# A change to a kernel

A Trainium2 kernel in raw Bass. Each change is traced through the code before it is run; then its result is given, and at the end why.

## The inputs

From the reference program:

~~~python
D_MODEL = 1024
BATCH = 1
SEQ = 256
DEPTH = 2
HEAD_DIM = 64
N_MIX_HEADS = D_MODEL // HEAD_DIM
A_Q_HEADS = N_MIX_HEADS // 2
A_KV_HEADS = 2
B_Q_HEADS = N_MIX_HEADS - A_Q_HEADS
B_KV_HEADS = 2
MIX_WIDTH = (A_Q_HEADS + B_Q_HEADS) * HEAD_DIM
QA_W = A_Q_HEADS * HEAD_DIM
KVA_W = A_KV_HEADS * HEAD_DIM
QB_W = B_Q_HEADS * HEAD_DIM
KVB_W = B_KV_HEADS * HEAD_DIM
IN_WIDTH = QA_W + 2 * KVA_W + QB_W + 2 * KVB_W
SPLITS = [QA_W, QA_W + KVA_W, QA_W + 2 * KVA_W, QA_W + 2 * KVA_W + QB_W,
          QA_W + 2 * KVA_W + QB_W + KVB_W]
BLOCK = 128
WINDOW = 128
GRID_W = 64
ROPE_THETA = 10000.0
ROPE_FREQS = HEAD_DIM // 4
PEER_HEADS = 8
PEER_NKEYS = 128
PEER_EXPERTS = PEER_NKEYS * PEER_NKEYS
PEER_DKEY = 256
PEER_TOPK = 16
PEER_CHUNK = 128
DEEPNORM_ALPHA = (2.0 * DEPTH) ** 0.25
DEEPNORM_BETA = (8.0 * DEPTH) ** -0.25
LN_EPS = 1e-5
RMS_EPS = 1e-6
NEG_INF = -1e30
DEPTH_2 = 1
MEM_LEN = 256
CONV_WIDTH = D_MODEL // 2
CONV_K = 3
ATT_HEADS = 8
KV_GROUPS = 2
def setup_inputs(seed=0):
    out = dict(first_inputs(seed))
    for name, value in second_inputs(seed + 1).items():
        if name != "x":
            out[name + "_2"] = value
    return out
def setup_inputs(seed=0):
    import zlib
    import numpy as np
    out = dict(_drawn_inputs(seed))
    spreads = {}
    factors = {'qn_g': 8.0,
     'kn_g': 7.188,
     'sink': 8.0,
     'gn_a_g': 3.714,
     'gn_b_g': 5.013,
     'pe_kc_2': 7.963}
    for name, (base, spread) in spreads.items():
        noise = np.random.default_rng([zlib.crc32(name.encode()), seed]).standard_normal(out[name].shape)
        drawn = base * np.exp(spread * noise) if base else spread * noise
        out[name] = __import__('jax').numpy.asarray(drawn.astype(out[name].dtype))
    for name, factor in factors.items():
        out[name] = (out[name] * factor).astype(out[name].dtype)
    return out
~~~

## The kernel

This version passes the check below. Parts that the changes do not touch are left out, as marked.

~~~python
import math
import numpy as np
import concourse.bass as bass
from concourse import mybir
from contextlib import ExitStack
P = 128
D = 1024
S = 256
DEPTH = 2
KB = D // P
TT = S // P
HD = 64
# ... lines 13 to 27 left out
FF = 2816
NFB = FF // P
# ... lines 30 to 37 left out
def build(nc, A, out):
# ... lines 39 to 42 left out
    with ctx:
# ... lines 44 to 125 left out
        chunk_free = [sem(f"chunk_free{s}") for s in (0, 1)]
# ... lines 127 to 196 left out
        dve_lows_done = sem("dve_lows_done")
# ... lines 198 to 261 left out
        ffT = region(0, NFB, S)
# ... lines 263 to 279 left out
        def _(sp):
            def stream(src, n):
                with sp.Fori(0, n // 2) as i:
                    for s in (0, 1):
                        sp.wait_ge(chunk_free[s], 2)
                        sp.sem_inc(chunk_free[s], -2)
                        sp.dma_start(ring[:, s, :], src(2 * i + s)).then_inc(chunk_in[s], 16)
            def load(src, s):
                sp.wait_ge(chunk_free[s], 2)
                sp.sem_inc(chunk_free[s], -2)
# ... lines 290 to 297 left out
            for s in (0, 1):
                sp.sem_inc(chunk_free[s], 2)
            gain(0, A["ln_in_g"], A["ln_in_b"])
            for l in range(DEPTH):
# ... lines 302 to 332 left out
                def load_u(c, s):
                    sp.wait_ge(chunk_free[s], 2)
                    sp.sem_inc(chunk_free[s], -2)
                    sp.dma_start(ring[:, s, :], A["peer_u"][l, c]).then_inc(chunk_in[s], 16)
                def load_v(c, s):
                    sp.wait_ge(chunk_free[s], 2)
                    sp.sem_inc(chunk_free[s], -2)
# ... lines 340 to 378 left out
            sp.wait_ge(arena_free, 1)
            sp.sem_inc(arena_free, -1)
            sp.dma_start(gains2[:, 0, :], A["norm_mix_pre_2"].partition_broadcast(P)).then_inc(mixgain_in, 16)
            load(A["w_in_2"][1], 1)
            for i, (dst, src) in enumerate((
                    (causal[:, :, :], A["c_causal"]), (cmpbias[:, :, :], A["c_cmpbias"]),
                    (cmpmask[:, :, :], A["c_cmpmask"]), (hmask[:, :], A["c_hmask"]),
                    (peT[:, :, :], A["pe_2"]), (convw[:, :, :], A["conv_2"]),
                    (w2k[:, :, :, :], A["w2_2"]), (invf[:, :], A["c_invf"].partition_broadcast(P)))):
                sp.dma_start(dst, src).then_inc(tables_in, 16)
            sp.dma_start(pos_f[:, :].bitcast(I32), A["pos_2"]).then_inc(tables_in, 16)
            stream(lambda c: A["w_in_2"][2 + c], N_CONV + N_PROJ2 - 2)
            gain(0, A["norm_attn_out_2"])
            stream(lambda c: A["w1_2"][c], 8)
            gain(1, A["norm_mix_post_2"], block2=True)
            for c in range(2):
                load(A["w_out_2"][c], c)
            sp.wait_ge(mem_free, 1)
            sp.sem_inc(mem_free, -1)
            for c in range(N_KV):
                sp.dma_start(kxT[:, 2 * c:2 * c + 2, :], kvs[0, c].rearrange("p (b n) -> p b n", b=2)
                             ).then_inc(kv_in, 16)
                sp.dma_start(vx[:, :, CW * c:CW * (c + 1)], kvs[1, c].rearrange("p (t n) -> p t n", t=TT)
                             ).then_inc(kv_in, 16)
            stream(lambda c: A["w_out_2"][2 + c], 2)
            gain(0, A["norm_x_pre_2"])
            stream(lambda c: A["w_q_x_2"][c], 4)
            gain(0, A["norm_x_post_2"])
            stream(lambda c: A["w_o_x_2"][c], 4)
            gain(1, A["norm_ffn_pre_2"], block2=True)
            stream(lambda c: A["w_gate_up_2"][c], NFB)
            gain(0, A["norm_ffn_post_2"])
            stream(lambda c: A["w_down_2"][c], NFB // 2 - 1)
            sp.wait_ge(chunk_free[0], 2)
            sp.sem_inc(chunk_free[0], -2)
            sp.dma_start(ring[:, 0, :], A["w_down_2"][NFB // 2 - 1]).then_inc(chunk_in[0], 16)
            for t in range(TT):
                for c in range(2):
                    sp.wait_ge(out_ready, 1)
                    sp.sem_inc(out_ready, -1)
                    cols = slice(512 * c, 512 * c + 512)
                    sp.dma_start(out[0, t * P:(t + 1) * P, cols], h[:, t, cols]).then_inc(out_done, 16)
            sp.wait_ge(out_done, 16 * 2 * TT)
        @block.gpsimd
        def _(pool):
            def own(ins):
                ins.then_inc(pool_own, 1)
                pool.wait_ge(pool_own, 1)
                pool.sem_inc(pool_own, -1)
            own(pool.memset(mhalf[:, :], -0.5))
            own(pool.memset(ones[:, :], 1.0))
            own(pool.memset(ident[:, :], 0.0))
            own(pool.memset(identa[:, :], 0.0))
            for m, v in ((ident, 1.0), (identa, ALPHA)):
                own(pool.affine_select(out=m[:, :], in_=m[:, :], compare_op=ALU.not_equal, fill=v,
                                       base=0, pattern=[[-1, P]], channel_multiplier=1))
            own(pool.iota(iota[:, :], pattern=[[1, P]], base=0, channel_multiplier=0,
                          allow_small_or_imprecise_dtypes=True))
            own(pool.iota(iota16[:, :], pattern=[[1, TOPK]], base=0, channel_multiplier=0,
                          allow_small_or_imprecise_dtypes=True))
            pool.sem_inc(consts_dve, 1)
            pool.sem_inc(consts_pe, 1)
            def power(n, at=0):
                pool.wait_ge(var_ready, 1)
                pool.sem_inc(var_ready, -1)
                pool.tensor_tensor(rstd[:, at:at + n], ve[:, at:at + n], mhalf[:, :].to_broadcast([P, n]),
                                   ALU.pow).then_inc(rstd_ready, 1)
            def powers_of_rows():
                for t in range(TT):
                    power(1, t)
                pool.wait_ge(rows_done, 1)
                pool.sem_inc(rows_done, -1)
            power(TT)
            def low(s, q, parts=3):
                pool.wait_ge(high_ready[q], 1)
                pool.sem_inc(high_ready[q], -1)
                part = pool.tensor_tensor(wl[:, q, :], ring[:, s, q * QW:(q + 1) * QW],
                                          wh[:, q, :].bitcast(F32), SUB)
                if q < parts - 1:
                    part.then_inc(parts_ready[q], 1)
# ... lines 459 to 465 stand in the diff
            def low_parts(n, parts=3):
                with pool.Fori(0, n // 2):
                    for s in (0, 1):
                        chunk(s, parts)
            def low_rest(n, parts=3):
                chunk(1, parts)
                with pool.Fori(0, n // 2 - 1):
                    for s in (0, 1):
                        chunk(s, parts)
            for l in range(DEPTH):
                if l:
                    low(0, 2)
                    low_rest(N_IN - 2)
                else:
                    low_parts(N_IN - 2)
                if l == 0:
                    pool.wait_ge(memvar_ready, 1)
                    pool.sem_inc(memvar_ready, -1)
                    pool.tensor_tensor(rstdm[:, :], rstdm[:, :], mhalf[:, :].to_broadcast([P, TT]),
                                       ALU.pow).then_inc(memrstd_ready, 1)
                low_parts(2)
                pool.wait_ge(qsc_ready, 1)
                pool.sem_inc(qsc_ready, -1)
                pool.wait_ge(rope_in, 16)
                pool.sem_inc(rope_in, -16)
                for k in (0, 1):
                    g = qsc[:, k * HD:(k + 1) * HD]
                    pool.tensor_tensor(ropeG[:, 2 * k, :, :], ropeA[:, 0, :, :],
                                       g.unsqueeze(1).to_broadcast([P, TT, HD]), MUL)
                    pairs = lambda x: x.rearrange("p (a b f) -> p a b f", a=2, b=2)
                    for t in range(TT):
                        for b in range(2):
                            pool.tensor_tensor(pairs(ropeG[:, 2 * k + 1, t, :])[:, :, b, :],
                                               pairs(ropeA[:, 1, t, :])[:, :, b, :], pairs(g)[:, :, 1 - b, :], MUL)
                own(pool.engine_nop())
                for q in (0, 1):
                    pool.wait_ge(high_ready[q], 1)
                    pool.sem_inc(high_ready[q], -1)
                    pool.tensor_tensor(wl[:, q, :], ring[:, 0, q * QW:(q + 1) * QW],
                                       wh[:, q, :].bitcast(F32), SUB).then_inc(parts_ready[0] if q == 0 else pool_own, 1)
                pool.wait_ge(pool_own, 1)
                pool.sem_inc(pool_own, -1)
                pool.sem_inc(parts_ready[1], 1)
                pool.sem_inc(chunk_free[0], 1)
                pool.wait_ge(var_ready, 1)
                pool.sem_inc(var_ready, -1)
                own(pool.tensor_tensor(rstd2[:, :], ve2[:, :], mhalf[:, :].to_broadcast([P, 20]), ALU.pow))
                heads = lambda x: x.rearrange("p (h d) -> p h d", d=HD)
                for t in range(TT):
                    x, y = heads(proj[:, t, 0:640]), heads(qkr[:, t, :])
                    t1, t2 = heads(tmp2[:, 0, 0:640]), heads(tmp2[:, 1, 0:640])
                    for k, hs in enumerate((slice(0, 8), slice(8, 10))):
                        n = hs.stop - hs.start
                        pool.tensor_tensor(t1[:, hs, :], x[:, hs, :],
                                           ropeG[:, 2 * k, t, :].unsqueeze(1).to_broadcast([P, n, HD]), MUL)
                        xs = x[:, hs, :].rearrange("p h (a b f) -> p h a b f", a=2, b=2)
                        ts = t2[:, hs, :].rearrange("p h (a b f) -> p h a b f", a=2, b=2)
                        sn = pairs(ropeG[:, 2 * k + 1, t, :])
                        for b in range(2):
                            pool.tensor_tensor(ts[:, :, :, b, :], xs[:, :, :, 1 - b, :],
                                               sn[:, :, b, :].unsqueeze(1).to_broadcast([P, n, 2, 16]), MUL)
                    own(pool.engine_nop())
                    own(pool.tensor_tensor(y, t1, t2, ADD))
                    own(pool.tensor_tensor(y, y, rstd2[:, 10 * t:10 * t + 10].unsqueeze(2)
                                           .to_broadcast([P, 10, HD]), MUL))
                pool.sem_inc(rotated_ready, 1)
                def kv_lows(s, q0):
                    for q in (q0, q0 + 1):
                        pool.wait_ge(high_ready[q], 1)
                        pool.sem_inc(high_ready[q], -1)
                        part = pool.tensor_tensor(wl[:, q, :], ring[:, s, q * QW:(q + 1) * QW],
                                                  wh[:, q, :].bitcast(F32), SUB)
                        if q < 3:
                            part.then_inc(parts_ready[q], 1)
                        else:
                            own(part)
                            pool.sem_inc(parts_ready[3], 1)
                            pool.sem_inc(chunk_free[s], 2)
                kv_lows(1, 0)
                pool.wait_ge(kv_begun, 1)
                pool.sem_inc(kv_begun, -1)
                kv_lows(1, 2)
                kv_lows(0, 0)
                power(16)
                kv_lows(0, 2)
                kv_lows(1, 0)
                power(4, 16)
                power(4, 24)
                kv_lows(1, 2)
                power(4, 20)
                low(0, 0)
                power(4, 28)
                low(0, 1)
                low(0, 2)
                low_rest(N_O)
                powers_of_rows()
                for q in range(4):
                    low(0, q, 4)
                low_rest(N_WQ, 4)
                pool.sem_inc(pool_lows_done, 1)
                with pool.Fori(0, N_ROUTE // 2):
                    for s in (0, 1):
                        for q in (0, 2):
                            pool.wait_ge(high_ready[q], 1)
                            pool.sem_inc(high_ready[q], -1)
                            pool.tensor_tensor(wl[:, q, :], ring[:, s, q * QW:(q + 1) * QW],
                                               wh[:, q, :].bitcast(F32), SUB).then_inc(
                                                   parts_ready[q] if q == 0 else pool_own, 1)
                        pool.wait_ge(pool_own, 1)
                        pool.sem_inc(pool_own, -1)
                        pool.sem_inc(parts_ready[2], 1)
                        pool.sem_inc(chunk_free[s], 1)
                pool.sem_inc(pool_lows_done, 1)
                pool.wait_ge(dve_lows_done, 1)
                pool.sem_inc(dve_lows_done, -1)
                powers_of_rows()
                low(0, 0)
                low(0, 1)
            low(0, 2)
            power(TT)
            low_rest(N_CONV + N_PROJ2)
            chunk(0)
            low(1, 0)
            low(1, 1)
            power(1)
            power(1, 1)
            low(0, 0)
            low(0, 1)
            low(1, 2)
            low(0, 2)
            chunk(1)
            powers_of_rows()
            low(0, 0)
            low(0, 1)
            low(0, 2)
            power(TT)
            low_rest(4)
            low_parts(4)
            powers_of_rows()
            low(0, 0)
# ... lines 606 to 612 stand in the diff
            power(1, 1)
        @block.tensor
        def _(pe):
            def evacuated():
                for s in (0, 1):
                    pe.wait_ge(slot_free[s], 1)
            def transposes(s, full, pairs):
                pe.wait_ge(slot_free[s], 1)
                pe.sem_inc(slot_free[s], -1)
                for dst, src in pairs:
                    n = src.shape[0]
                    last = pe.transpose(dst, src, ident[0:n, 0:n])
                last.then_inc(full[s], 1)
            def spin(n):
                for _ in range(n):
                    pe.matmul(PS[:, 0, :], xh[:, 0, P:S], xh[:, 1:5, P:S], start=True, stop=True)
            def to_xT(src, idle=0, mid=0, halves=True, between=0, last=0):
                if idle:
                    pe.wait_ge(slot_free[0], 1)
                    spin(idle)
                def spin_on_weights(n):
                    for _ in range(n):
                        pe.matmul(PS[:, 0, :], wh[:, 0, 0:P], wh[:, 0, :], start=True, stop=True)
                for t in range(TT):
                    if t:
                        pe.wait_ge(highs_in, 1)
                        pe.sem_inc(highs_in, -1)
                        pe.wait_ge(slot_free[0], 1)
                        spin_on_weights(mid)
                    pe.wait_ge(slot_free[2 + t], 1)
                    pe.sem_inc(slot_free[2 + t], -1)
                    for i in (0, 1):
                        if t and i:
                            spin_on_weights(between)
                        if halves or i == 0:
                            pe.wait_ge(src_ready, 1)
                            pe.sem_inc(src_ready, -1)
                        for k in range(4 * i, 4 * i + 4):
                            turn = pe.transpose(ps2(2 + t)[:, k * P:(k + 1) * P], src[:, t, k * P:(k + 1) * P],
                                                ident[:, :])
                        turn.then_inc(act_full[2 + t], 1)
                spin_on_weights(last)
            def xh_in(t, i):
                pe.wait_ge(xh_half[t][i], 1)
                pe.sem_inc(xh_half[t][i], -1)
            def xl_in(i):
                for t in range(TT):
                    if i == 0:
                        pe.wait_ge(xl_half[t], 1)
                        pe.sem_inc(xl_half[t], -1)
                    else:
                        pe.wait_ge(slot_free[2 + t], 1)
            def first_rows(full):
                pe.wait_ge(slot_free[0], 1)
                pe.sem_inc(slot_free[0], -1)
                for t in range(TT):
                    for q in range(4):
                        if q % 2 == 0:
                            xh_in(t, q // 2)
                        for k in range(2):
                            pe.matmul(PS[:, t, 0:CW], xh[:, 2 * q + k, t * P:(t + 1) * P],
                                      wh[:, q, k * CW:(k + 1) * CW], start=q + k == 0, stop=False)
                for q in range(4):
                    if q % 2 == 0:
                        xl_in(q // 2)
                    pe.wait_ge(parts_ready[q], 1)
                    pe.sem_inc(parts_ready[q], -1)
                    for t in range(TT):
                        for k in range(2):
                            for i, (x, w) in enumerate(((xl, wh), (xh, wl))):
                                last = pe.matmul(PS[:, t, 0:CW], x[:, 2 * q + k, t * P:(t + 1) * P],
                                                 w[:, q, k * CW:(k + 1) * CW], start=False, stop=q + k + i == 5)
                    if q < 3:
                        last.then_inc(parts_free[q], 1)
                last.then_inc(full[0], 1)
            def first_cols(full):
                pe.wait_ge(slot_free[0], 1)
                pe.sem_inc(slot_free[0], -1)
                def cols(b, k):
                    return slice(k * CW + b * P, k * CW + (b + 1) * P)
# ... lines 693 to 1042 left out
            def compress(kv, c, j0=0, j1=8):
# ... lines 1044 to 1051 left out
                if j1 == 8 and c < 3:
                    last.then_inc(chunk_free[s], 2)
# ... lines 1054 to 1240 left out
            chunks(NFB, first_cols, chunk_by_cols, dve_full, row_scales, x_used)
            for c in range(NFB // 2 - 1):
                weigh(c == 0, 2 * (c % 4))
            weigh_banks(2 * ((NFB // 2 - 1) % 4))
        @block.scalar
        def _(act):
# ... lines 1247 to 1292 left out
            def evac(s, dst, src, parts=None):
                act.wait_ge(act_full[s], 1)
                act.sem_inc(act_full[s], -1)
                if parts is not None:
# ... lines 1297 to 1543 left out
            def halves_out(kv):
                side_in()
                act.sem_inc(chunk_free[1], 2)
# ... lines 1547 to 1616 left out
            high_parts(NFB, squares_to_xT, silu, peel=1, next_first=True)
            high_parts(NFB // 2, begun=True)
# ... lines 1619 to 1625 left out
        def _(dve):
# ... lines 1627 to 1829 left out
            def low(s, q, freed=1):
                dve.wait_ge(high_ready[q], 1)
                dve.sem_inc(high_ready[q], -1)
                part = dve.tensor_tensor(wl[:, q, :], ring[:, s, q * QW:(q + 1) * QW],
                                         wh[:, q, :].bitcast(F32), SUB)
                if q < 3:
                    part.then_inc(parts_ready[q], 1)
                else:
                    own(part)
                    dve.sem_inc(parts_ready[3], 1)
                    dve.sem_inc(chunk_free[s], freed)
# ... lines 1841 to 1916 left out
            for l in range(DEPTH):
# ... lines 1918 to 2263 left out
                dve.sem_inc(dve_lows_done, 1)
# ... lines 2265 to 2486 left out
                own(dve.tensor_tensor(x, v[:, :, 0:HD], bc(den[:, u % 2, :].unsqueeze(2), 4, HD), MUL))
                if u == 1:
                    own(dve.tensor_copy(hidT[:, :, :], PS[:, 6, 260:260 + 4 * NCMP].rearrange("p (b n) -> p b n", b=2)))
                    dve.sem_inc(hidT_ready, 1)
                elif u == 2:
                    own(dve.tensor_copy(krow[0:NCMP, :], PS[0:NCMP, 6, 260:260 + 2 * HD]))
                elif u == 3:
                    dve.tensor_copy(kcT[0:HD, 0:NCMP], PS[0:HD, 6, 260:260 + NCMP])
                    own(dve.tensor_copy(kcT[HD:P, NCMP:2 * NCMP], PS[HD:P, 6, 260:260 + NCMP]))
                    dve.sem_inc(kcT_ready, 1)
                dve.sem_inc(slot_free[s], 1)
                if u == 2:
                    keys_rotated()
                if w:
                    own(dve.tensor_tensor(o, o, x, ADD))
            mix_gain = gains0[:, 0, :]
            attention(8, lambda u, s: shift(u, s, -SQ, n=P * (1 + u % 2)), finish2,
                      None, branch)
            own(dve.tensor_tensor(tmp1[:, 1, 0:512], o_all[:, 1, 0:512], mix_gain[:, 0:512], MUL))
            dve.sem_inc(src_ready, 1)
            dve.sem_inc(gain_free[0], 1)
            sum_of_squares(o_all[:, 1, 0:512], 1, mv[:, 1, 0:1])
            own(dve.engine_nop())
            ask_one(1)
            low_xT(4, 4, 2)
            for t in range(TT):
                power_in()
            residual_rows(1, 0, True)
            halves_low_xT()
            low(0, 3)
            scales_of_rows(0)
            power_in()
            for i, c in enumerate((1.0 / 16, -1.0 / 16)):
                dve.tensor_scalar(qscale[:, i, :], rstd[:, 0:TT], c, None, MUL)
            own(dve.engine_nop())
            low(1, 3)
            low(0, 3)
            low(1, 3)
            def cross_shift(i):
                t, p = i // 2, i % 2
                r = slice(2 * p, 2 * p + 2)
                dve.wait_ge(dve_full[0], 1)
                dve.sem_inc(dve_full[0], -1)
                own(dve.tensor_reduce(mx[:, t, r], PS[:, i, :].rearrange("p (r n) -> p r n", r=2), AX.X, MAX))
                dve.tensor_scalar(mxn[:, t, r], mx[:, t, r], qscale[:, 1, t:t + 1], None, MUL).then_inc(shifted_ready, 1)
            def cross_finish(i):
                t, p = i // 2, i % 2
                r = slice(2 * p, 2 * p + 2)
                dve.wait_ge(dve_full[3], 1)
                dve.sem_inc(dve_full[3], -1)
                own(dve.reciprocal(den[:, t, r], den[:, t, r]))
                own(dve.tensor_tensor(o_all[:, t, 512 * p:512 * p + 512].rearrange("p (r d) -> p r d", r=2),
                                      PS[:, 6 + p, :].rearrange("p (r d) -> p r d", r=2),
                                      bc(den[:, t, r].unsqueeze(2), 2, S), MUL))
                if t == 0:
                    dve.sem_inc(cross_taken, 1)
                if p:
                    dve.sem_inc(src_ready, 1)
            for i in range(4):
                cross_shift(i)
            for i in range(4):
                cross_finish(i)
            halves_low_xT()
            low(0, 3)
            residual_rows(0, 1)
            halves_low_xT()
            low(0, 3)
            scales_of_rows(1)
            row_scales()
            dve.sem_inc(act_used, 2)
            def gate_up(s, at):
                take_rows(s)
                dve.tensor_tensor(gsc[:, s, :], PS[:, 2 * s, 0:S], rowsc, MUL).then_inc(gate_scaled, 1)
                own(dve.tensor_tensor(ffT[:, at, :], PS[:, 2 * s + 1, 0:S], rowsc, MUL))
                dve.sem_inc(slot_free[s], 1)
                dve.wait_ge(silu_done, 1)
                dve.sem_inc(silu_done, -1)
                own(dve.tensor_tensor(ffT[:, at, :], ffT[:, at, :], sil[:, s, :], MUL))
                dve.sem_inc(act_used, 1)
            def stage_down(c, j):
# ... lines 2567 to 2582 stand in the diff
                stage_down(0, j)
            gate_up(1, NFB - 1)
            low(0, 3)
            for j in range(2):
                stage_down(1, j)
            for c in range(NFB // 2 - 1):
                for j in range(2):
                    dve.wait_ge(wst_used[j], 1)
                    dve.sem_inc(wst_used[j], -1)
                    dve.sem_inc(parts_free[2 * j + 1], 1)
                    if c + 2 < NFB // 2:
                        stage_down(c + 2, j)
                low(1 - c % 2, 3)
            residual_out(0)
def by_chunk(w):
    n = w.shape[-1]
    return w.reshape(KB, P, n // CW, CW).transpose(2, 1, 0, 3).reshape(n // CW, P, CHUNK)
def rows_of_tiles(a):
    return np.ascontiguousarray(a.reshape(TT, P, *a.shape[1:]).swapaxes(0, 1))
def shape_constants():
    f = np.float32
    t = np.arange(S)
    dist = np.abs(t[:, None] - t[None, :])
    slopes = (2.0 ** (-(np.arange(1, 9, dtype=f) * 8.0 / 8))).astype(f)
    bias = np.where(dist[:, None, :] <= 128, -(slopes[None, :, None] * dist[:, None, :].astype(f)), f(NEG)) / f(SQ)
    inv = (f(10000.0) ** (-np.arange(16, dtype=f) / f(16))).astype(f)
    pos = np.stack([t // 64, t % 64], -1).astype(f)
    ang = (pos[:, :, None] * inv).astype(f)
    cos = np.stack([np.cos(ang)] * 2, 2).reshape(S, HD)
    sin = np.stack([-np.sin(ang), np.sin(ang)], 2).reshape(S, HD)
    valid = (np.arange(NCMP)[None, :] * 16 + CMPJ - 1) <= t[:, None]
    head = np.zeros((P, 8), f)
    head[np.arange(120), np.arange(120) // NCMP] = 1.0
    return {
        "c_biasB": rows_of_tiles(bias[:, PAIRS, :].astype(f)),
        "c_ropeA": np.ascontiguousarray(
            np.stack([rows_of_tiles(cos), rows_of_tiles(sin)], 1).astype(f)),
        "c_causal": rows_of_tiles(np.where(t[None, :] <= t[:, None], f(0), f(NEG))),
        "c_cmpbias": rows_of_tiles(np.where(valid, f(0), f(NEG))),
        "c_cmpmask": rows_of_tiles(valid.astype(f)),
        "c_hmask": head,
        "c_invf": (f(10000.0) ** (-np.arange(32, dtype=f) / f(32))).astype(f),
    }
def layout(x):
    a = dict(shape_constants())
    heads = lambda at: [at + HD * i + j for i in PERM for j in range(HD)]
    cols = heads(768) + list(range(1280, 1536)) + heads(0) + list(range(512, 768))
    w = x["w_in"][:, :, cols]
    a["w_in"] = np.stack([by_chunk(m) for m in w])
    pairs = np.array([HD * i + j for i in PAIRS for j in range(HD)])
    both = np.concatenate([pairs, 512 + pairs])
    a["w_o"] = np.stack([by_chunk(m[both]) for m in x["w_o"]])
    a["peer_wq"] = np.stack([by_chunk(m) for m in x["peer_wq"]])
    a["peer_keys"] = x["peer_keys"].transpose(0, 4, 1, 2, 3).reshape(DEPTH, P, PH, 2 * NK)
    a["peer_u"] = x["peer_u"].reshape(DEPTH, NK, NPAIR, 2, KB, P).transpose(0, 2, 5, 3, 4, 1).reshape(
        DEPTH, NPAIR, P, CHUNK)
    a["peer_v"] = x["peer_v"].reshape(DEPTH, NK, NPAIR, CHUNK).transpose(0, 2, 1, 3)
    a["gn_g"] = np.concatenate([x["gn_a_g"], x["gn_b_g"]], 1)[:, both]
    a["qk_g"] = np.concatenate([x["qn_g"], x["kn_g"]], 1)
    for n in ("x", "ln_in_g", "ln_in_b", "ln1_g", "ln1_b", "ln2_g", "ln2_b", "mem_2",
              "norm_mix_pre_2", "norm_mix_post_2", "norm_x_pre_2", "norm_mem_2",
              "norm_x_post_2", "norm_ffn_pre_2", "norm_ffn_post_2"):
        a[n] = x[n]
    p = np.arange(P)
    a["pos_2"] = x["positions_2"][0][np.stack([p, P + p, CMPJ - 1 + 16 * np.minimum(p, NCMP - 1)], 1)]
    a["sink"] = x["sink"][:, PAIRS]
    a["norm_attn_out_2"] = x["norm_attn_out_2"][pairs]
    w = x["w_in_2"]
    g0 = w.shape[1] - 24
    cols = list(range(1536)) + heads(1536) + list(range(2048, g0)) + [g0 + 3 * i + c for i in PAIRS for c in range(3)]
    wide = np.zeros((D, (N_CONV + N_PROJ2) * CW), w.dtype)
    wide[:, :len(cols)] = w[:, cols]
    a["w_in_2"] = by_chunk(wide)
    w1 = np.stack([x["w1_kc_2"], x["w1_vc_2"]]).reshape(2, 4, 8, HD, CW).transpose(0, 1, 3, 2, 4)
    a["w1_2"] = np.concatenate([w1, w1], 2).reshape(8, P, CHUNK)
    a["w2_2"] = np.stack([x["w2_kc_2"], x["w2_vc_2"]]).reshape(2, 2, P, HD).transpose(2, 0, 1, 3)
    pe = np.stack([x["pe_kc_2"], x["pe_vc_2"]]).transpose(2, 0, 1)
    a["pe_2"] = np.concatenate([pe, pe], 0)
    a["conv_2"] = np.concatenate([x["conv_w_2"], x["norm_conv_out_2"][None]], 0).reshape(4, 4, P).transpose(2, 1, 0)
    a["w_out_2"] = by_chunk(x["w_out_2"][np.concatenate([np.arange(512), 512 + pairs])])
# ... lines 2663 to 2665 left out
    a["w_gate_up_2"] = by_chunk(w.reshape(D, 2, NFB, P).transpose(0, 2, 1, 3).reshape(D, 2 * FF))
    a["w_down_2"] = x["w_down_2"].reshape(NFB // 2, 2, P, D).transpose(0, 2, 1, 3).reshape(NFB // 2, P, CHUNK)
# ... lines 2668 to 2679 left out
~~~

## The check

Each version is built for the chip and then run in the instruction-level simulator with its race detector on. The run must end, and the outputs must be finite and agree with the reference within bounds. A version can fail by a data race, a semaphore race, a deadlock, NaN or inf, wrong values, a read of memory that it has not written, or a refusal by the build. The simulator fills memory that was never written with NaN and refuses most reads of bytes that still belong to an earlier tile. The race detector takes semaphore waits and drains, with what follows from them, as order. Queue order serves between TensorE's matmuls and transposes, except in the row-tile case below; on another engine it does not order a compute instruction's write after an earlier compute instruction's read, whatever the distance. It also counts as data races, when nothing orders them, two engines on one PSUM bank and 32-partition quadrant, reads included; two matmuls from different row tiles of one tiling mode into one bank and quadrant; and two Pool instructions in which different Q7 cores both read or both write the same 16 partitions, the cores being counted from each operand's start partition. A wait on an engine's compute instruction covers its earlier compute instructions. Most reads of SBUF or PSUM bytes last written under another tensor's name are refused, padding included.

## Change 1, to the kernel above

~~~diff
--- before.py
+++ after.py
@@ -459,7 +459,7 @@
                 else:
                     own(part)
                     pool.sem_inc(parts_ready[q], 1)
-                    pool.sem_inc(chunk_free[s], parts - 2)
+                    pool.sem_inc(chunk_free[s], max(parts - 2, 1))
             def chunk(s, parts=3):
                 for q in range(parts):
                     low(s, q, parts)
@@ -606,7 +606,9 @@
             low(0, 1)
             low(0, 2)
             power(TT)
-            low_rest(NFB)
+            low_rest(NFB, 2)
+            pool.wait_ge(dve_lows_done, 1)
+            pool.sem_inc(dve_lows_done, -1)
             low_parts(NFB // 2 - 1)
             chunk(0)
             power(1)
@@ -2567,16 +2569,20 @@
                 f, k = ffT[:, 2 * c + j, :], 2 * (c % 4) + j
                 own(dve.tensor_copy(xh[:, k, :], f))
                 dve.tensor_tensor(xl[:, k, :], f, xh[:, k, :].bitcast(F32), SUB).then_inc(wst_ready[j], 1)
+            def two_lows(s):
+                low(s, 2)
+                low(s, 3)
             gate_up(0, 0)
-            low(1, 3)
+            two_lows(1)
             gate_up(1, 1)
             with dve.Fori(1, NFB // 2 - 1) as i:
                 for s in (0, 1):
-                    low(s, 3)
+                    two_lows(s)
                     gate_up(s, 2 * i + s)
-            low(0, 3)
+            two_lows(0)
             gate_up(0, NFB - 2)
-            low(1, 3)
+            two_lows(1)
+            dve.sem_inc(dve_lows_done, 1)
             dve.wait_ge(x_used, 1)
             dve.sem_inc(x_used, -1)
             for j in range(2):
~~~

### Trace

1. Hunks in order.
 (a) Pool `low`: the `chunk_free[s]` increment becomes `max(parts - 2, 1)`. Touches `chunk_free`.
 (b) Pool: `low_rest(NFB)` becomes `low_rest(NFB, 2)`, followed by a wait on and a decrement of `dve_lows_done`. Touches `wl[:, 2, :]`, `high_ready[2]`, `parts_ready[2]`, `dve_lows_done`.
 (c) DVE: new `two_lows(s)` = `low(s, 2)` then `low(s, 3)`, replacing `low(s, 3)` at four places in the gate/up phase, then `dve.sem_inc(dve_lows_done, 1)`.

2. Hunk (a), arithmetic. For parts=3, max(1,1)=1; for parts=4, max(2,1)=2; both unchanged. For parts=2 the old value was 0, the new one 1. SP needs `wait_ge(chunk_free[s], 2)`. With parts=2, Pool gives 1 after q=1, and DVE's `low(s, 3)` gives `freed=1`. Total 2, so slots are refilled.

3. Could the slot be refilled while a quarter is still being read? Pool's increment follows `own(part)` on q=1, and a wait on that covers q=0. DVE's increment follows `own(part)` on q=3, which covers its q=2 read of `ring[:, s, ...]`. ACT's reads for each quarter come before the matching `high_ready[q]`, and all four are awaited by Pool or DVE before their increments. Could two increments of one engine make the 2? The next increment of either engine for that slot needs highs of the refilled slot, hence the DMA, hence SP's decrement. Both increments belong to one chunk.

4. Hunk (b), chunk counts, NFB = 22. Pool: chunk 0 is `low(0, 0)`, `low(0, 1)`, `low(0, 2)` with the default parts=3. Then `low_rest(22, 2)`: `chunk(1, 2)` is chunk 1, and `Fori(0, 10)` with two slots gives chunks 2 to 21. Each does q=0 and q=1.
 DVE: chunk 0 has `low(0, 3)` only, before `scales_of_rows(1)`. `two_lows(1)` is chunk 1. `Fori(1, 10)` has nine trips: i=1 gives chunks 2, 3; i=5 gives 10, 11; i=9 gives 18, 19. Then `two_lows(0)` is chunk 20 and `two_lows(1)` chunk 21. That is 1+18+2 = 21 chunks, slots matching parity. Every quarter of every chunk has exactly one consumer.

5. Can DVE's first `wait_ge(high_ready[2], 1)`, for chunk 1, be met by chunk 0's increment meant for Pool? Pool waits, decrements, computes, `own`s, and only then increments `parts_ready[2]`. PE needs it for chunk 0's products; the printed `first_rows` shows the form, while the body of `first_cols` is mostly left out. DVE reaches `two_lows(1)` only after `gate_up(0, 0)`, whose first act is `take_rows(0)`, then a read of PSUM banks 0 and 1 holding the finished chunk 0. Pool's decrement is therefore before DVE's wait. ACT's second increment of `high_ready[2]` follows `parts_free[2]` of chunk 0, as `last.then_inc(parts_free[q], 1)` shows in that form.

6. The other handover: Pool's `low_parts(NFB // 2 - 1)` uses q=2 again for `w_down_2`. Could Pool take chunk 21's `high_ready[2]`? Pool first waits `dve_lows_done`, which DVE raises after `low(1, 3)` of chunk 21, past `low(1, 2)`'s decrement. So Pool's wait sees only the down chunk. The ACT increment for down chunk 0, even with `next_first=True`, must pass the release of `wh[:, 2, :]` by PE, which consumes DVE's `parts_ready[2]`. DVE in the down phase uses q=3 only: `low(0, 3)` and `low(1 - c % 2, 3)`.

7. `parts_ready[2]` has incrementers Pool (chunk 0), DVE (1 to 21), Pool (down). Can increments of two engines mix at one PE wait? Each new part 2 follows a `high_ready[2]` that follows `parts_free[2]` from PE's previous use, and PE waits and decrements before those matmuls. One at a time.

8. Data in `wl[:, 2, :]`: DVE's write comes after Pool's of the preceding chunk and after PE's reads, by the same `parts_free[2]` to `high_ready[2]` path; so does Pool's return. `wh[:, 2, :]` is rewritten by ACT only after PE used the part that DVE's completed instruction announced through `then_inc`. The attached increment is a completion signal, as the Trainium skill's PSUM page requires. The two engines otherwise touch disjoint q slices.

9. `dve_lows_done`: in the depth loop DVE raises it and Pool waits and decrements it each layer. Could a leftover 1 satisfy the new wait? The printed uses pair one for one; lines left out show no printed second waiter. The new DVE increment sits after gate/up products that need Pool lows issued after the loop's last decrement. So it is both zero beforehand and ordered.

10. Deadlock. DVE's `low(s, 2)` sits directly before `low(s, 3)`, which already waited for ACT's later quarter. PE needs part 2 of chunk c, which DVE gives after `gate_up` of c-1. That `gate_up` needs PE's chunk c-1 and `silu_done` of c-1. ACT's silu waits for `gate_scaled` of c-1. A cycle would need ACT to demand `parts_free[2]` of chunk c before the silu of c-1, that is, highs of c+1 at q=2 issued ahead of it. The body of `high_parts` is left out; highs of chunk c itself need `parts_free` of c-1, which does not depend on the moved work of c. No cycle shows in the printed lines.

11. End of the phase: chunk 20, `two_lows(0)`, `gate_up(0, 20)`, `two_lows(1)`, then the increment, before `wait_ge(x_used, 1)`. Does DVE's progress to that increment need Pool's down lows? It needs chunk 21's q=2 and q=3 highs, chunk 20's rows and its `silu_done`, not Pool's down lows; Pool's q=0, q=1 for chunks 20 and 21 precede its wait. Pool then resumes with down chunk 0. No `power` request lies between, since `power(1)` comes after `chunk(0)` in both texts. Down counts remain 10+1 = 11 on Pool with parts=3.

12. Legality: `low(s, 2)` uses the existing DVE `low`, with SBUF operands starting at the same partition and slices within four quarters; its `q < 3` branch exists. No new buffer, and the subtraction gives the same values on the Vector engine. DVE's q=2 instruction is followed by q=3 into another slice, with no same-engine read of its result.

13. Weighing: the riskiest new access is DVE's wait on `high_ready[2]` shared with Pool. It is closed at the start by `gate_up(0, 0)` standing before `two_lows(1)`, and at the end by `pool.wait_ge(dve_lows_done, 1)`. What remains is the unseen order inside ACT's `high_parts` and PE's column chunks. The forecast is a pass.

Verdict before the run: it passes the check (chance of passing: 87 in 100).

### Result

The version passed the check. It also gave the right result on a Trainium2 chip.

## Why change 1 passed

A near version failed with a semaphore race:

~~~text
SemaphoreRace: Pool (I-2019) waits for semaphore $104 high_ready2 >= 1 but is not ordered after DVE (I-17927) (decremented it to 0), which can make it false again: on hardware the wait may pass before that, after it, or never.
~~~

From that version to this one:

~~~diff
--- before.py
+++ after.py
@@ -608,4 +608,6 @@
             power(TT)
             low_rest(NFB, 2)
+            pool.wait_ge(dve_lows_done, 1)
+            pool.sem_inc(dve_lows_done, -1)
             low_parts(NFB // 2 - 1)
             chunk(0)
@@ -2581,4 +2583,5 @@
             gate_up(0, NFB - 2)
             two_lows(1)
+            dve.sem_inc(dve_lows_done, 1)
             dve.wait_ge(x_used, 1)
             dve.sem_inc(x_used, -1)
~~~

The change moves quarter 2 of gate/up chunks 1 to 21 from Pool to DVE, so `high_ready[2]` gets two waiters in turn: Pool for chunk 0, DVE for 21 chunks, Pool again for the `w_down_2` chunks. The handovers are where it could most easily break.

The way back is closed by `dve.sem_inc(dve_lows_done, 1)` after the last `two_lows(1)`, paired with `pool.wait_ge(dve_lows_done, 1)` before `low_parts(NFB // 2 - 1)`. Without the pair, Pool after chunk 21's quarters 0 and 1 goes on to quarters 0, 1 and then 2 of the down weights, and nothing the checker accepts orders its `wait_ge(high_ready[2], 1)` after DVE's decrement. The near version lacks exactly these three lines, and its message names that pair: Pool (I-2019) waits on `high_ready2` and is not ordered after DVE (I-17927), which decremented it to 0. The rule, that a wait must be ordered after another engine's decrement that could make it false, comes from the message.

The way in needs no new semaphore: `gate_up(0, 0)` stands before `two_lows(1)`, and its rows of chunk 0 likely need Pool's part 2, announced after Pool's decrement. `chunk_free` still reaches 2, by `max(parts - 2, 1)` plus DVE's `freed=1`.

The trace in hindsight. The forecast was right. Step 6 decided it: it asks whether Pool could take chunk 21's `high_ready[2]` and closes this with the `dve_lows_done` wait, the lines whose absence failed the near version. Step 4's count holds: 1 + 18 + 2 = 21 chunks on DVE, and 1 + 20 on Pool.

Steps 5, 7 and 8 rest partly on left-out lines, since they take the form of `first_rows` for `first_cols` and the order of ACT's highs. Step 9 on other uses of `dve_lows_done` and step 10 on `high_parts` rest on left-out lines too. The pass settles those doubts for the checker; the chip run gave the right result.

To carry over. When one quarter's work passes from one engine to another and back, check both handovers of the semaphore they share: each new waiter must be ordered after the other engine's last decrement, not merely find the right count.
